# A change to a kernel

A Trainium2 kernel in Tile for eight cores. Each change is traced through the code before it is run; then its result is given, and at the end why.

## The inputs

From the reference program:

~~~python
D_MODEL = 1024
BATCH = 1
SEQ = 256
DEPTH = 2
GRID_W = 64
CTX_LEN = 256
N_MIXERS = 2
N_HYENA = (DEPTH + N_MIXERS - 1) // N_MIXERS
N_MLSTM = DEPTH // N_MIXERS
N_SUB = 3
N_MOD = 3 * N_SUB
D_FF = 2816
NORM_EPS = 1e-6
POS_BASE = 10000.0
HY_ORDER = 2
HY_SHORT = 3
HY_EMB = 33
HY_BANDS = (HY_EMB - 1) // 2
HY_FILT_HIDDEN = 64
HY_DECAY_SLOW = -math.log(1e-2) / 1.5
HY_DECAY_FAST = -math.log(1e-2) / 0.3
ML_INNER = 2 * D_MODEL
ML_HEADS = 4
ML_HEAD_DIM = ML_INNER // ML_HEADS
ML_QKV_BLOCK = 4
ML_CONV = 3
ML_CHUNK = 64
ML_NORM_EPS = 1e-5
ML_FGATE_BIAS_LO = 3.0
ML_FGATE_BIAS_HI = 6.0
kernel_name = 'hyena_mlstm_macaron_dit'
~~~

## The kernel

This version passes the check below. Parts that the changes do not touch are left out, as marked.

~~~python
import math
import numpy as np
import ml_dtypes
from concourse import mybir
import concourse.bass as bass
ACT = mybir.ActivationFunctionType
ALU = mybir.AluOpType
AX = mybir.AxisListType
ET = mybir.EngineType
BF = mybir.dt.bfloat16
F32 = mybir.dt.float32
A8 = ("core_a", "core_b", "hbm")
A4 = ("core_a", "core_b")
RG = [list(range(8))]
def input_shard_spec():
    return {
# ... lines 17 to 29 left out
        "ml_conv_b": (None, A4),
        "ml_norm_g": (None, A4),
        "ml_skip": (None, A4),
# ... lines 33 to 39 stand in the diff
    d, n = 1024, 256
    quarter = d // 4
    omega = 1.0 / (10000.0 ** (np.arange(quarter, dtype=np.float64) / quarter))
# ... lines 43 to 47 left out
    emb = np.concatenate([np.broadcast_to(re[:, None], (rows, 64, d // 2)),
                          np.broadcast_to(ce[None], (rows, 64, d // 2))], -1).reshape(n, d)
    t["pos"] = np.concatenate([emb.T, np.tile(np.eye(128), (8, 1))], 1).astype(np.float32)
    tt = np.arange(n, dtype=np.float64)
# ... lines 52 to 57 stand in the diff
    th = 2 * math.pi * np.outer(tt, f) / 512
    C = np.cos(th)
    S = np.sin(th)
    ny = (-1.0) ** tt
    SI = -S.copy()
    SI[:, 0] = ny
    dft = np.concatenate([C, SI], 1)
# ... lines 65 to 77 left out
    for half in range(2):
# ... lines 79 to 83 left out
    sel = np.zeros((32, 2, 34), np.float32)
# ... lines 85 to 90 left out
    s2 = np.zeros((2, 258), np.float32)
    s2[0, 0:128] = 1
    s2[1, 128:256] = 1
# ... lines 94 to 100 stand in the diff
    nc = tc.nc
    V, SC, PE, GP, SP = nc.vector, nc.scalar, nc.tensor, nc.gpsimd, nc.sync
    T = {k: nc.inline_tensor(v, name="tbl_" + k) for k, v in _tables().items()}
    pid = nc.partition_id(engines=[ET.SP, ET.DVE])
    head = pid // 2
    half = pid % 2
    SYNC = mybir.DependencyInfo(mybir.DependencyClass.Sync, mybir.DependencyReason.DATA)
    MS = {ET.PE, ET.SP, ET.Activation, ET.DVE}
    with tc.manual_schedule(engines=MS), tc.sbuf_pool(name="const", bufs=1) as cp, tc.sbuf_pool(name="work", bufs=2) as wk, \
# ... lines 110 to 117 stand in the diff
            return pt.tile(shape, dt, name=name, tag="tr")
        clk = {"t": 0.0, "last": None, "bytes": 0.0}
        def mm(out, lhsT, rhs, start, stop, n):
# ... lines 121 to 127 stand in the diff
            for _ in range(min(n, len(pending))):
                if pending[0][2] and pending[0][2] not in passed:
                    return
                key, fn, _ = pending.pop(0)
                clk["bytes"] += max(SIZE.get(key, 0.27), 0.1)
                d = fn()
                if inst is not None:
                    tc.add_manual_dep(d.ins, inst.ins.name, SYNC, reason="pace")
# ... lines 136 to 139 left out
        def load(key, out, in_, after=None):
            pending.append((key, lambda: dma(out, in_, SIZE.get(key, 0.27), 1.1), after))
        recent = []
        def dma(out, in_, size=0.0, limit=None):
            d = SP.dma_start(out=out, in_=in_)
            if limit:
                tot = size
                for q, n in reversed(recent):
                    tot += n
                    if tot > limit:
                        tc.add_manual_dep(d.ins, q.ins.name, SYNC, reason="depth")
                        break
            recent.append((d, size))
            return d
        cs = ct([128, 2], BF, "cs")
        ada = [ct([128, 9216], BF, "ada")] * 2
        idb = ct([128, 128], BF, "idb")
        vp = ct([67, 128], BF, "vp")
        xs = ct([128, 2, 2, 128], BF, "xs")
        posid = ct([128, 384], F32, "posid")
        posr = posid[:, 0:256]
        idf = posid[:, 256:384]
        wi = [ct([128, 2, 8, 352], BF, "wi%d" % i) for i in range(2)] * 2
        wo = [ct([128, 3, 1024], BF, "wo%d" % i) for i in range(2)] * 2
# ... lines 164 to 166 left out
        fv = ct([64, 4], BF, "fv")
        feats = ct([33, 256], F32, "feats")
# ... lines 169 to 181 stand in the diff
        msk = ct([128, 2, 256], BF, "msk")
        sel = ct([32, 2, 34], F32, "sel")
        s2 = ct([2, 258], F32, "s2")
        bgi = ct([2, 1], BF, "bgi")
        bgf = ct([34, 1], BF, "bgf")
# ... lines 187 to 199 stand in the diff
        dma(fv[:, 2:4], ins["hy_f_freq"][0].rearrange("o k -> k o"))
        dma(xs[:, 1], ins["ctx"][0].rearrange("(i p) f -> p i f", p=128))
        dma(fw2b[:], ins["hy_f_w2"][0])
# ... lines 203 to 217 left out
        for g in range(2):
            for h in range(2):
                load("wi0", *q_wi(0, g, h))
            if g == 0:
                load("fl", w3[0:64], ins["hy_f_w3"][0].rearrange("k (j n) -> k j n", n=1024)[:, :, sl])
                load("fl", w3[64:65], ins["hy_f_b3"].rearrange("o (j n) -> o j n", n=1024)[:, :, sl])
        q_wo(0)
# ... lines 225 to 231 stand in the diff
        load("vp", vp[28:31, :], ins["hy_b_in"].rearrange("o (j n) -> (o j) n", n=1024)[:, sl])
        load("vp", vp[31:34, :], ins["hy_conv_b"].rearrange("o (j n) -> (o j) n", n=1024)[:, sl])
        load("vp", vp[34:43, :], ins["hy_conv_w"].rearrange("o w (j n) -> (o w j) n", n=1024)[:, sl])
        load("vp", vp[43:55, :], ins["ml_conv_w"].rearrange("o w (t n) -> (o w t) n", n=128))
        load("vp", vp[55:59, :], ins["ml_conv_b"].rearrange("o (t n) -> (o t) n", n=128))
        load("vp", vp[59:63, :], ins["ml_norm_g"].rearrange("o (t n) -> (o t) n", n=128))
        load("vp", vp[63:67, :], ins["ml_skip"].rearrange("o (t n) -> (o t) n", n=128))
# ... lines 239 to 245 stand in the diff
        q_ffn(1)
        for j in range(9):
            load("ada1", ada[1][:, 1024 * j:1024 + 1024 * j], ins["ada_w"][1][:, 1024 * j:1024 + 1024 * j], "m0")
        q_ffn(2)
        load("mlc", bdm[:], T["bdm"][:].rearrange("p (a b) -> p a b", b=4))
        for i, nm in enumerate(("ml_w_q", "ml_w_k", "ml_w_v")):
# ... lines 252 to 258 left out
        load("mlc", bgi[:], bg[:, 0, bass.ds(head, 1)])
        load("mlc", bgf[32:34, :], bg[:, 1, bass.ds(head, 1)])
        usrc = ins["ml_w_up"][0].rearrange("(k p) n -> p k n", p=128)
# ... lines 262 to 268 stand in the diff
        mhalf = ct([128, 2], F32, "mhalf")
        V.memset(mhalf[:], -0.5)
        def xchg(stream, parts):
            outs_ = [p[0] for p in parts]
            with tc.collective(replica_groups=RG, shared_outs=outs_, sems=len(parts), stream=stream) as cc:
                incs = []
                for s, (o, i, kw) in zip(cc.sems, parts):
                    incs.append(cc.remote_dma_broadcast_einops(o, i, remote_sem=s, **kw))
                for s, inc, (o, i, kw) in zip(cc.sems, incs, parts):
                    cc.wait_inc(s, inc, acquire=[o])
        def copy_any(i, out, in_):
            if i % 2:
                return SC.copy(out=out, in_=in_)
            return V.tensor_copy(out=out, in_=in_)
# ... lines 283 to 289 stand in the diff
            return vt2[:, r:r + n]
        def ada_send(l, c0, n, key):
            need(key)
            p = mm_ps("adap")
            pv = p[:, 0:n * 16].rearrange("p (n s c) -> p n s c", s=8, c=2)
# ... lines 295 to 317 left out
        CI = {"L": 0, "C": 1}
        hs = {}
        G = {}
# ... lines 321 to 369 stand in the diff
            def gv(f, g):
# ... lines 371 to 377 stand in the diff
                M = 128 if f < 2 else 96
                pp = [pre[f], gv(f, 1)] if first else [gv(f, 0), gv(f, 1)]
# ... lines 380 to 413 stand in the diff
            fvf = ct([64, 4], F32, "fvf")
            V.tensor_copy(out=fvf[:], in_=fv[:])
# ... lines 416 to 424 left out
            for layer in range(2):
# ... lines 426 to 436 left out
                if layer == 0:
                    h1 = ct([64, 256], F32, "h1f")
                    SC.activation(h1[:], w[:], ACT.Sin)
                    cur, wgt = h1, w2f
                else:
# ... lines 442 to 449 stand in the diff
                V.tensor_tensor(out=hk[:, t].rearrange("p a n -> p (a n)"), in0=p[:], in1=hc["wins"][t][:], op=ALU.mult)
            for o in range(2):
# ... lines 452 to 454 left out
            ks = ct([128, 2, 2, 2, 128], BF, "ks")
# ... lines 456 to 493 left out
            dgh = ct([128, 3, 3, 128], BF, "dgh")
# ... lines 495 to 497 left out
            cbn = ct([128, 2], F32, "cbn")
            V.tensor_tensor(out=cbn[:], in0=vcol(31, 2), in1=nrm[:], op=ALU.mult)
# ... lines 500 to 509 stand in the diff
            rs = rstd(nm, sr)
            xp = wt([128, 3, 258], BF, "hxp" + nm)
            GP.memset(xp[:, :, 0:1], 0.0)
            GP.memset(xp[:, :, 257:258], 0.0)
            bt = wt([128, 3], F32, "hbt" + nm)
# ... lines 515 to 547 left out
            for o in range(2):
# ... lines 549 to 576 left out
                py = mm_ps("py")
# ... lines 578 to 581 left out
                zn = wt([128, 256], BF, "zn" + nm)
                V.tensor_tensor(out=zn[:], in0=a[:], in1=xo[:, o], op=ALU.mult)
                z = zn[:]
            zg = wt([128, 8, 256], BF, "rv" + nm)
            xchg(nm, [(zg[:], z, dict(repeat="R p f -> S p R f"))])
            ensure("m0c")
# ... lines 588 to 593 stand in the diff
                mm(po[:, 0:256], hwo[:, k, :], zg[:, k, :], k == 0, k == 7, 256)
            h2 = wt([128, 256], F32, "h" + nm)
# ... lines 596 to 601 stand in the diff
            for i in range(3):
                for t in range(4):
                    V.tensor_tensor(bd[:, i, t], wqr[:, i, t].unsqueeze(1).to_broadcast([128, 32, 4]), bdm[:], op=ALU.mult)
            dgm = ct([128, 4, 3, 128], BF, "dgm")
# ... lines 606 to 608 left out
            xm = ct([128, 4, 2, 258], BF, "xm", "hwi")
# ... lines 610 to 626 left out
            for hf in range(2):
                V.tensor_scalar(out=gw[:, :, :, hf, :], in0=gp[:, 0:128].rearrange("p (a di h) -> p a h di", a=8, h=4), scalar1=0.5, scalar2=None, op0=ALU.mult)
            bgif = ct([2, 1], F32, "bgif")
# ... lines 630 to 645 stand in the diff
            def up(t):
                p = ps_[t] = mm_ps("xm")
                for k in range(8):
                    mm(p[:, 0:257], wup[:, 0, k, 128 * t:128 * t + 128], ev[:, k, 0:257], k == 0, k == 7, 257)
            def evac(t):
                p = ps_[t]
                bt = wt([128, 1], F32, "mbt" + nm)
                V.tensor_copy(out=bt[:], in_=p[:, 256:257])
                t1 = wt([128, 256], BF, "t1" + nm)
                V.tensor_tensor(out=t1[:], in0=p[:, 0:256], in1=rb[:], op=ALU.mult)
                SC.activation(xm[:, t, b, 1:257], t1[:], ACT.Identity, bias=bt[:])
            def conv(t):
                q = mm_ps("mcv")
                for w in range(3):
                    mm(q[:, 0:256], dgm[:, t, w, :], xm[:, t, b, w:w + 256], w == 0, w == 2, 256)
                SC.activation(xc[:, t, 256 * b:256 * b + 256], q[:, 0:256], ACT.Silu, bias=vcol(55 + t))
            up(0)
            up(1)
            rb = ml["rb" + nm] = bcast(nm, rs)
            evac(0)
            evac(1)
            yield 0
            up(2)
            evac(2)
            conv(0)
            yield 0
            up(3)
            evac(3)
# ... lines 674 to 681 stand in the diff
                yield from gen
            ensure("m0a" if nm == "L" else "hC")
            pq = payload(nm, G["gs00"], G["m0a"][:, 0, c:c + 1])
            yield 0.9
            yield from ffn(nm, 0, *pq, lambda: (ensure("m0b"), G["g00"][:, c:c + 1])[1])
            pq = payload(nm, G["gs01"], G["m0b"][:, 1, c:c + 1])
# ... lines 688 to 690 left out
            pq = payload(nm, G["gs02"], G["m0c"][:, 1, c:c + 1])
# ... lines 692 to 700 left out
        done = set()
        def background():
# ... lines 703 to 766 left out
            yield ("at", 65.0)
            yield from ml_prep()
# ... lines 769 to 777 stand in the diff
                del gens[n], ready[n]
                return
            ready[n] = y[1] if isinstance(y, tuple) else clk["t"] + y
            pump(None, 1000)
        def ensure(ev):
            while ev not in done:
                advance("B")
        advance("B")
# ... lines 786 to 911 stand in the diff
        V.bn_aggr(out=mv[:], in_=st6[:])
        ve = ct([128, 1], F32, "ve")
# ... lines 914 to 967 stand in the diff
~~~

## The check

Each version is built for the chip and then run in the instruction-level simulator with its race detector on. The run must end, and the outputs must be finite and agree with the reference within bounds. A version can fail by a data race, a semaphore race, a deadlock, NaN or inf, wrong values, a read of memory that it has not written, or a refusal by the build. The simulator fills memory that was never written with NaN and refuses most reads of bytes that still belong to an earlier tile. Tile gives a tile its slot at its first write; tiles of one tag take their slots in the order in which the code first writes them, while other ready work may be reordered; a deadlock over slots is found when the kernel is built.

## Change 1, to the kernel above

~~~diff
--- before.py
+++ after.py
@@ -33,7 +33,7 @@
         "ml_w_q": (None, A4, None, None),
         "ml_w_k": (None, A4, None, None),
         "ml_w_v": (None, A4, None, None),
-        "ml_w_down": (None, None, A8),
+        "ml_w_down": (None, A4, None),
     }
 def _tables():
     t = {}
@@ -52,6 +52,7 @@
     tn = tt / (n - 1)
     bands = np.linspace(1e-4, 15, 16)
     ang = (2 * math.pi / n) * tt[:, None] * bands[None]
+    t["idb"] = np.eye(128)
     t["feats"] = np.ascontiguousarray(np.concatenate([tn[:, None], np.cos(ang), -np.sin(ang)], -1).T).astype(np.float32)
     t["ntn"] = np.ascontiguousarray(-tn.reshape(2, 128).T).astype(np.float32)
     f = np.arange(256, dtype=np.float64)
@@ -94,7 +95,7 @@
     s2[0, 256] = 1
     s2[1, 257] = 1
     t["s2"] = s2
-    for k in ("dft", "kdft", "idft", "bdm", "msk"):
+    for k in ("dft", "kdft", "idft", "bdm", "idb", "msk"):
         t[k] = np.ascontiguousarray(t[k]).astype(ml_dtypes.bfloat16)
     return t
 def kernel(tc, ins, outs):
@@ -110,8 +111,14 @@
             tc.psum_pool(name="ps", bufs=6) as ps, tc.psum_pool(name="pt", bufs=2) as pt:
         def ct(shape, dt, name, tag=None):
             return cp.tile(shape, dt, name=name, tag=tag or name)
+        ONE = ("ev", "rv", "sb", "zg", "hi", "hx", "fa", "fr", "fw", "ks", "wi", "ss", "sr", "pa", "pb", "pc", "pd",
+               "za", "zn", "zt", "hb", "yf", "sq", "SD", "gs", "gr", "gf", "gi", "gl", "hf", "fo")
         def wt(shape, dt, name, bufs=None, tag=None):
-            return wk.tile(shape, dt, name=name, tag=tag or name, bufs=bufs or (1 if (tag or name)[:2] in ("ev", "rv", "sb", "zg", "hi", "hx", "fa", "fr", "fw", "ks", "wi", "ss", "sr", "pa", "pb", "pc", "pd", "za", "zn", "zt", "hb", "yf", "sq") else 2))
+            if tag is None:
+                tag = name
+                if name[-1] in "PQ" and name[:-1] != "h":
+                    tag = name[:-1] + {"P": "L", "Q": "C"}[name[-1]]
+            return wk.tile(shape, dt, name=name, tag=tag, bufs=bufs or (1 if tag[:2] in ONE else 2))
         def mm_ps(name="mm"):
             return ps.tile([128, 512], F32, name=name, tag="mm")
         def tr_ps(shape, dt, name="tr"):
@@ -121,7 +128,7 @@
             clk["last"] = PE.matmul(out, lhsT, rhs, start=start, stop=stop)
             clk["t"] += max(n, 60) / 2100.0 + 0.003
         SIZE = {"wi0": 0.36, "wi1": 0.36, "wi2": 0.36, "wi3": 0.36, "fl": 0.05, "vp": 0.03, "mlc": 0.05,
-                "hwi": 0.5, "hwo": 0.5, "wdn": 1.0, "wup": 0.52}
+                "hwi": 0.5, "hwo": 0.5, "wdn": 0.27, "wup": 0.52}
         pending = []
         passed = set()
         def pump(inst, n=1):
@@ -169,13 +176,14 @@
         ntn = ct([128, 2], F32, "ntn")
         w3 = ct([65, 4, 128], BF, "w3")
         dcy = ct([128, 4, 128], BF, "dcy")
-        dft = ct([128, 2, 512], BF, "dft")
+        hyA = ct([128, 4096], BF, "hyA")
+        dft = hyA[:, 0:1024].rearrange("p (a b) -> p a b", a=2)
         kdft = ct([128, 2, 384], BF, "kdft")
-        idft = ct([128, 4, 256], BF, "idft")
+        idft = hyA[:, 1024:2048].rearrange("p (a b) -> p a b", a=4)
         hwi = ct([128, 3, 8, 128], BF, "hwi")
         hwo = ct([128, 8, 128], BF, "hwo")
         wup = ada[0][:, 0:8192].rearrange("p (a k n) -> p a k n", a=2, k=8)
-        wdn = ct([128, 16, 128], BF, "wdn")
+        wdn = hyA[:].rearrange("p (a b) -> p a b", a=4)
         bdm = ct([128, 32, 4], BF, "bdm")
         wqr = ct([128, 3, 4, 4], BF, "wqr")
         wgl = ct([128, 3, 4, 16], BF, "wgl")
@@ -187,13 +195,14 @@
         sl = bass.ds(pid * 128, 128)
         dma(cs[:, 0:1], ins["c"].rearrange("o k -> k o"))
         dma(cs[:, 1:2], ins["c_ctx"][:].unsqueeze(1))
+        dma(idb[:], T["idb"][:])
+        dma(xs[:, 0], ins["x"][0].rearrange("(i p) f -> p i f", p=128))
         dma(ada[0][:, 0:2048], ins["ada_w"][0][:, 0:2048])
+        dma(vp[18:24, :], ins["norm_g"].rearrange("l s n -> (l s) n"))
+        dma(vp[0:18, :], ins["ada_b"].rearrange("l (j n) -> (l j) n", n=1024)[:, sl])
+        dma(posid[:], T["pos"][sl, :])
         dma(dcy[:], ins["hy_log_decay"][0].rearrange("a b n -> (a b) n").unsqueeze(0).to_broadcast([128, 4, 128]))
         dma(ntn[:], T["ntn"][:])
-        dma(xs[:, 0], ins["x"][0].rearrange("(i p) f -> p i f", p=128))
-        dma(posid[:], T["pos"][sl, :])
-        dma(vp[18:24, :], ins["norm_g"].rearrange("l s n -> (l s) n"))
-        dma(vp[0:18, :], ins["ada_b"].rearrange("l (j n) -> (l j) n", n=1024)[:, sl])
         dma(fw1b[:], ins["hy_f_w1"][0])
         dma(feats[:], T["feats"][:])
         dma(fv[:, 0:1], ins["hy_f_b1"].rearrange("o k -> k o"))
@@ -225,7 +234,7 @@
         for j in range(2, 5):
             load("ada0a", ada[0][:, 1024 * j:1024 + 1024 * j], ins["ada_w"][0][:, 1024 * j:1024 + 1024 * j])
         load("kdft", kdft[:], T["kdft"][:].rearrange("p (a b) -> p a b", a=2))
-        load("dft", dft[:], T["dft"][:].rearrange("p (a b) -> p a b", a=2))
+        load("dft", dft, T["dft"][:].rearrange("p (a b) -> p a b", a=2))
         load("vp", vp[24:25, :], ins["final_g"][:].unsqueeze(0))
         load("vp", vp[25:26, :], ins["hy_b_out"][:, :])
         load("vp", vp[26:28, :], ins["hy_skip"][0])
@@ -239,7 +248,7 @@
         hsrc = ins["hy_w_in"][0].rearrange("(k p) n -> p k n", p=128)
         for j in range(3):
             load("hwi", hwi[:, j], hsrc[:, :, bass.ds(pid * 128 + 1024 * j, 128)])
-        load("idft", idft[:], T["idft"][:].rearrange("p (a b) -> p a b", a=4))
+        load("idft", idft, T["idft"][:].rearrange("p (a b) -> p a b", a=4))
         for j in range(5, 9):
             load("ada0b", ada[0][:, 1024 * j:1024 + 1024 * j], ins["ada_w"][0][:, 1024 * j:1024 + 1024 * j])
         load("hwo", hwo[:], ins["hy_w_out"][0].rearrange("(k p) n -> p k n", p=128))
@@ -262,7 +271,8 @@
         for j in range(2):
             for h in range(2):
                 load("wup", wup[:, j, 4 * h:4 * h + 4], usrc[:, 4 * h:4 * h + 4, bass.ds(head * 512 + 2048 * j, 512)], "m1")
-        load("wdn", wdn[:], ins["ml_w_down"][0].rearrange("(k p) n -> p k n", p=128))
+        for j in range(4):
+            load("wdn", wdn[:, j], ins["ml_w_down"][0][128 * j:128 * j + 128], "hyC")
         q_ffn(3)
         onesb = ct([128, 1], BF, "onesb")
         V.memset(onesb[:], 1.0)
@@ -283,7 +293,6 @@
         silc = ct([128, 2], BF, "silc")
         SC.activation(silc[:], onesb[:].to_broadcast([128, 2]), ACT.Silu)
         SC.activation(silc[:], cs[:], ACT.Silu)
-        V.tensor_copy(out=idb[:], in_=idf)
         vt = ct([128, 67], F32, "vt")
         vt2 = ct([128, 67], F32, "vt2")
         def vcol(r, n=1):
@@ -321,49 +330,55 @@
         def payload(nm, gs, shift):
             h = hs[nm]
             c = CI[nm]
-            pl = wt([128, 258], BF, "pl" + nm)
-            V.tensor_scalar(out=pl[:, 0:256], in0=h[:], scalar1=gs[:, c:c + 1], scalar2=None, op0=ALU.mult)
-            V.tensor_copy(out=pl[:, 256:258], in_=shift.to_broadcast([128, 2]))
-            sq = wt([128, 256], BF, "sq" + nm)
+            n = h.shape[1]
+            pl = wt([128, n + 2], BF, "pl" + nm)
+            V.tensor_scalar(out=pl[:, 0:n], in0=h[:], scalar1=gs[:, c:c + 1], scalar2=None, op0=ALU.mult)
+            V.tensor_copy(out=pl[:, n:n + 2], in_=shift.to_broadcast([128, 2]))
+            ev = wt([128, 8, n + 2], BF, "ev" + nm)
+            xchg(nm, [(ev[:], pl[:], dict(repeat="R p f -> S p R f"))])
+            sq = wt([128, n], BF, "sq" + nm)
             SC.activation(sq[:], h[:], ACT.Square)
-            return pl, sq
-        def send(nm, pl, sq):
+            return ev, sq
+        def send(nm, sq):
+            nt = sq.shape[1] // 128
             sp = tr_ps([128, 2], F32, "ssp")
-            for i in range(2):
+            for i in range(nt):
                 mm(sp[:, i:i + 1], sq[:, 128 * i:128 * i + 128], onesb[:], True, True, 1)
-            ss = wt([128, 2], F32, "ss" + nm)
-            V.tensor_copy(out=ss[:], in_=sp[:])
-            ev = wt([128, 8, 258], BF, "ev" + nm)
-            sr = wt([128, 8, 2], F32, "sr" + nm)
-            xchg(nm, [(ev[:], pl[:], dict(repeat="R p f -> S p R f")),
-                      (sr[:], ss[:], dict(repeat="R p i -> S p R i"))])
-            return ev, sr
+            ss = wt([128, nt], F32, "ss" + nm)
+            V.tensor_copy(out=ss[:], in_=sp[:, 0:nt])
+            sr = wt([128, 8, nt], F32, "sr" + nm)
+            xchg(nm + "s", [(sr[:], ss[:], dict(repeat="R p i -> S p R i"))])
+            return sr
         def rstd(nm, sr):
-            xx = wt([128, 2], F32, "xx" + nm)
+            nt = sr.shape[2]
+            xx = wt([128, nt], F32, "xx" + nm)
             V.tensor_reduce(out=xx[:], in_=sr[:].rearrange("p r i -> p i r"), axis=AX.X, op=ALU.add)
             V.tensor_scalar(out=xx[:], in0=xx[:], scalar1=1.0 / 1024, scalar2=1e-6, op0=ALU.mult, op1=ALU.add)
-            rs = wt([128, 2], F32, "rs" + nm)
-            GP.tensor_tensor(rs[:], xx[:], mhalf[:], op=ALU.pow)
+            rs = wt([128, nt], F32, "rs" + nm)
+            GP.tensor_tensor(rs[:], xx[:], mhalf[:, 0:nt], op=ALU.pow)
             return rs
         def bcast(nm, rs):
+            nt = rs.shape[1]
             bp = tr_ps([128, 256], F32, "bp")
-            for i in range(2):
+            for i in range(nt):
                 mm(bp[:, 128 * i:128 * i + 128], rs[:, i:i + 1].to_broadcast([128, 128]), idf, True, True, 512)
-            rb = wt([128, 256], F32, "rb" + nm)
-            SC.copy(out=rb[:], in_=bp[:])
+            rb = wt([128, 128 * nt], F32, "rb" + nm)
+            SC.copy(out=rb[:], in_=bp[:, 0:128 * nt])
             return rb
         def reduce_update(nm, rv, gate):
+            n = rv.shape[2]
             sp = mm_ps("sum")
             for r in range(8):
-                mm(sp[:, 0:256], idb[:], rv[:, r, :], r == 0, r == 7, 256)
-            h2 = wt([128, 256], F32, "h" + nm)
-            V.scalar_tensor_tensor(out=h2[:], in0=sp[:, 0:256], scalar=gate, in1=hs[nm][:], op0=ALU.mult, op1=ALU.add)
+                mm(sp[:, 0:n], idb[:], rv[:, r, :], r == 0, r == 7, n)
+            h2 = wt([128, n], F32, "h" + nm)
+            V.scalar_tensor_tensor(out=h2[:], in0=sp[:, 0:n], scalar=gate, in1=hs[nm][:], op0=ALU.mult, op1=ALU.add)
             hs[nm] = h2
-        def ffn(nm, i, pl, sq, gate):
-            ev, sr = send(nm, pl, sq)
-            yield 3.0
+        def ffn(nm, i, ev, sq, gate):
+            n = ev.shape[2] - 2
+            sr = send(nm, sq)
+            yield 2.3 if n == 256 else 1.6
             need("wi%d" % i)
-            hid = wt([128, 3, 256], BF, "hid" + nm)
+            hid = wt([128, 3, n], BF, "hid" + nm)
             rs = rstd(nm, sr)
             rb = None
             first = i == 0 and nm == "L"
@@ -371,7 +386,7 @@
                 M = 128 if f < 2 else 96
                 p = mm_ps("gv")
                 for k in range(8):
-                    mm(p[0:M, 0:257], wi[i][:, g, k, 128 * f:128 * f + M], ev[:, k, 0:257], k == 0, k == 7, 257)
+                    mm(p[0:M, 0:n + 1], wi[i][:, g, k, 128 * f:128 * f + M], ev[:, k, 0:n + 1], k == 0, k == 7, n + 1)
                 return p
             pre = [gv(f, 0) for f in range(3)] if first else None
             for f in range(3):
@@ -380,34 +395,37 @@
                 if f == 0:
                     rb = bcast(nm, rs)
                 bb = wt([128, 2], F32, "bb" + nm)
-                t1 = wt([128, 256], BF, "t1" + nm)
-                t2 = wt([128, 256], BF, "t2" + nm)
-                sg = wt([128, 256], BF, "sg" + nm)
-                V.tensor_copy(out=bb[0:M, 0:1], in_=pp[0][0:M, 256:257])
-                V.tensor_tensor(out=t1[0:M], in0=pp[0][0:M, 0:256], in1=rb[0:M], op=ALU.mult)
+                t1 = wt([128, n], BF, "t1" + nm)
+                t2 = wt([128, n], BF, "t2" + nm)
+                sg = wt([128, n], BF, "sg" + nm)
+                V.tensor_copy(out=bb[0:M, 0:1], in_=pp[0][0:M, n:n + 1])
+                V.tensor_tensor(out=t1[0:M], in0=pp[0][0:M, 0:n], in1=rb[0:M], op=ALU.mult)
                 SC.activation(sg[0:M], t1[0:M], ACT.Silu, bias=bb[0:M, 0:1])
-                V.tensor_copy(out=bb[0:M, 1:2], in_=pp[1][0:M, 256:257])
-                V.tensor_tensor(out=t2[0:M], in0=pp[1][0:M, 0:256], in1=rb[0:M], op=ALU.mult)
+                V.tensor_copy(out=bb[0:M, 1:2], in_=pp[1][0:M, n:n + 1])
+                V.tensor_tensor(out=t2[0:M], in0=pp[1][0:M, 0:n], in1=rb[0:M], op=ALU.mult)
                 V.scalar_tensor_tensor(out=hid[0:M, f, :], in0=t2[0:M], scalar=bb[0:M, 1:2], in1=sg[0:M], op0=ALU.add, op1=ALU.mult)
                 yield 0
             need("wo%d" % i)
-            sb = wt([128, 8, 256], BF, "sb" + nm)
-            ob = [mm_ps("wo") for _ in range(4)]
+            sb = wt([128, 8, n], BF, "sb" + nm)
+            per = 512 // n
+            nb = 8 // per
+            ob = [mm_ps("wo") for _ in range(nb)]
             def wmm(m, f):
                 M = 128 if f < 2 else 96
-                mm(ob[m // 2][:, 256 * (m % 2):256 * (m % 2) + 256], wo[i][0:M, f, 128 * m:128 * m + 128], hid[0:M, f, :], f == 0, f == 2, 256)
-            for b in range(4):
+                mm(ob[m // per][:, n * (m % per):n * (m % per) + n], wo[i][0:M, f, 128 * m:128 * m + 128], hid[0:M, f, :], f == 0, f == 2, n)
+            for b in range(nb):
                 for f in range(2):
-                    wmm(2 * b, f)
-            for b in range(4):
-                wmm(2 * b, 2)
-                for f in range(3):
-                    wmm(2 * b + 1, f)
-                copy_any(b, sb[:, 2 * b:2 * b + 2, :], ob[b][:].rearrange("p (a b) -> p a b", a=2))
+                    wmm(per * b, f)
+            for b in range(nb):
+                wmm(per * b, 2)
+                for j in range(1, per):
+                    for f in range(3):
+                        wmm(per * b + j, f)
+                copy_any(b, sb[:, per * b:per * b + per, :], ob[b][:].rearrange("p (a b) -> p a b", a=per))
             passed.add("%s%d" % (nm, i))
-            rv = wt([128, 8, 256], BF, "rv" + nm)
+            rv = wt([128, 8, n], BF, "rv" + nm)
             xchg(nm, [(rv[:], sb[:], dict(rearrange="R p S f -> S p R f"))])
-            yield 3.2
+            yield 3.0 if n == 256 else 2.2
             reduce_update(nm, rv, gate())
         hc = {}
         def filters():
@@ -442,8 +460,8 @@
                     SC.activation(h2a[0:64, :], w[:], ACT.Sin)
                 yield 2.5
             need("kdft")
-            hk = ct([128, 2, 4, 128], BF, "hk")
-            hsq = ct([128, 2, 4, 128], BF, "hsq")
+            hk = hyA[:, 2048:3072].rearrange("p (a b c) -> p a b c", a=2, b=4)
+            hsq = hyA[:, 3072:4096].rearrange("p (a b c) -> p a b c", a=2, b=4)
             for t in range(2):
                 p = mm_ps("flt3")
                 mm(p[:], h2a[:, 128 * t:128 * t + 128], w3[:].rearrange("k j n -> k (j n)"), True, True, 512)
@@ -500,10 +518,10 @@
             skp = ct([128, 2], F32, "skp")
             V.tensor_tensor(out=skp[:], in0=vcol(26, 2), in1=inv[:], op=ALU.mult)
             hc.update(dgh=dgh, cbn=cbn, skp=skp)
-        def hyena(nm, pl, sq):
+        def hyena(nm, ev, sq):
             c = CI[nm]
-            ev, sr = send(nm, pl, sq)
-            yield 3.0
+            sr = send(nm, sq)
+            yield 2.3
             ensure("hy")
             need("hwi")
             kf, nrm, dgh, cbn, skp = (hc[k] for k in ("kf", "nrm", "dgh", "cbn", "skp"))
@@ -588,6 +606,7 @@
             hb = wt([128, 256], F32, "hb" + nm)
             SC.activation(hb[:], hs[nm][:], ACT.Identity, bias=G["gb1"][:, c:c + 1])
             yield 2.9
+            passed.add("hy" + nm)
             need("hwo")
             po = mm_ps("hout")
             for k in range(8):
@@ -596,6 +615,11 @@
             V.scalar_tensor_tensor(out=h2[:], in0=po[:, 0:256], scalar=G["g01"][:, c:c + 1], in1=hb[:], op0=ALU.mult, op1=ALU.add)
             hs[nm] = h2
         ml = {}
+        xc = ct([128, 4, 512], BF, "xc")
+        kk = ct([128, 4, 512], BF, "kk")
+        vv = ct([128, 4, 512], BF, "vv")
+        qq = ct([128, 4, 128], BF, "qq")
+        MM = ct([2, 2, 512], F32, "MM")
         def ml_prep():
             need("mlc")
             bd = ct([128, 3, 4, 32, 4], BF, "bd")
@@ -630,16 +654,21 @@
             V.tensor_copy(out=bgif[:], in_=bgi[:])
             bgff = ct([34, 1], F32, "bgff")
             V.tensor_copy(out=bgff[32:34, :], in_=bgf[32:34, :])
-            xc = ct([128, 4, 512], BF, "xc")
-            ml.update(bdf=bdf, gw=gw, dgm=dgm, xm=xm, xc=xc, bgif=bgif, bgff=bgff)
-        def ml_stream(nm, pl, sq):
+            fc = ct([2, 512], F32, "fc", "e1")
+            gg = ct([2, 512], F32, "gg", "hwo")
+            one2 = ct([2, 256], F32, "one2", "h1f")
+            V.memset(one2[:], 1.0)
+            ml.update(fc=fc, gg=gg, one2=one2)
+            ml.update(bdf=bdf, gw=gw, dgm=dgm, xm=xm, bgif=bgif, bgff=bgff)
+        def ml_stream(nm, ev, sq):
             c = CI[nm]
             b = 1 - c
-            ev, sr = send(nm, pl, sq)
-            yield 3.0
+            sr = send(nm, sq)
+            yield 2.3
             ensure("ml")
             need("wup")
-            xm, xc, dgm = ml["xm"], ml["xc"], ml["dgm"]
+            xm, dgm, bdf = ml["xm"], ml["dgm"], ml["bdf"]
+            gwf = ml["gw"][:].rearrange("p a h f d -> p a (h f d)")
             rs = rstd(nm, sr)
             ml["ev" + nm] = ev
             ps_ = {}
@@ -674,8 +703,81 @@
             conv(1)
             yield 0
             conv(2)
-            yield 0.5
+            yield 0.7
             conv(3)
+            if nm == "L":
+                uo = ct([128, 8, 129], BF, "uo", "dgh")
+                V.tensor_copy(out=uo[:, :, 0:128], in_=ev[:, :, bass.ds(half * 128, 128)])
+                V.tensor_copy(out=uo[:, :, 128:129], in_=ev[:, :, 256:257])
+                ro = ct([128, 128], F32, "ro")
+                V.tensor_copy(out=ro[:], in_=rb[:, bass.ds(half * 128, 128)])
+            yield 0.7
+            gps = mm_ps("gates")
+            for t in range(4):
+                mm(gps[0:32, 0:256], gwf[:, t], xc[:, t, 256 * b:256 * b + 256], t == 0, False, 256)
+                mm(gps[0:32, 0:256], gwf[:, 4 + t], xm[:, t, b, 1:257], False, t == 3, 256)
+            gsn = wt([32, 256], F32, "gsn")
+            V.tensor_copy(out=gsn[:], in_=gps[0:32, 0:256])
+            grv = wt([32, 256], F32, "grv")
+            xchg("A", [(grv[:], gsn[:], dict(rearrange="R (S g) f -> S (R g) f"))])
+            if nm == "L":
+                xco = ct([128, 4, 128], BF, "xco")
+                V.tensor_copy(out=xco[:], in_=xc[:, :, bass.ds(half * 128 + 256, 128)])
+                sx = ct([128, 4, 128], BF, "sx")
+                sz = ct([128, 4, 128], BF, "sz")
+                for t in range(4):
+                    p = mm_ps("pzz")
+                    for k in range(8):
+                        mm(p[:, 0:129], wup[:, 1, k, 128 * t:128 * t + 128], uo[:, k, :], k == 0, k == 7, 129)
+                    bt = wt([128, 1], F32, "zbt")
+                    V.tensor_copy(out=bt[:], in_=p[:, 128:129])
+                    t1 = wt([128, 128], BF, "zt1")
+                    V.tensor_tensor(out=t1[:], in0=p[:, 0:128], in1=ro[:], op=ALU.mult)
+                    SC.activation(sz[:, t], t1[:], ACT.Silu, bias=bt[:])
+                pq = mm_ps("pq")
+                for t in range(4):
+                    mm(pq[:, 128 * t:128 * t + 128], bdf[:, 0, t], xco[:, t], True, True, 128)
+                SC.copy(out=qq[:].rearrange("p t n -> p (t n)"), in_=pq[:])
+            else:
+                yield 2.0
+            for t in range(4):
+                p = mm_ps("pk")
+                mm(p[:, 0:256], bdf[:, 1, t], xc[:, t, 256 * b:256 * b + 256], True, True, 256)
+                SC.copy(out=kk[:, t, 256 * b:256 * b + 256], in_=p[:, 0:256])
+            if nm == "C":
+                yield 0
+            gates(b, grv)
+            for st in range(2):
+                p = mm_ps("pv")
+                for t in range(4):
+                    mm(p[:, 128 * t:128 * t + 128], xm[:, t, b, 1 + 128 * st:129 + 128 * st], bdf[:, 2, t], True, True, 128)
+                SC.copy(out=vv[:, 2 * b + st], in_=p[:])
+            if nm == "L":
+                for t in range(4):
+                    V.tensor_scalar(out=sx[:, t], in0=xco[:, t], scalar1=vcol(63 + t), scalar2=None, op0=ALU.mult)
+                V.tensor_tensor(out=sx[:], in0=sx[:], in1=sz[:], op=ALU.mult)
+                for t in range(4):
+                    V.tensor_scalar(out=sz[:, t], in0=sz[:, t], scalar1=vcol(59 + t), scalar2=None, op0=ALU.mult)
+                ml.update(sx=sx, sz=sz)
+        def gates(b, grv):
+            n0 = 256 * b
+            fc, gg, one2 = ml["fc"], ml["gg"], ml["one2"]
+            gt = mm_ps("gt")
+            mm(gt[0:34, 0:256], sel[:, 0], grv[:], True, False, 1024)
+            mm(gt[0:34, 0:256], sel[:, 1], grv[:, ::-1], False, True, 1024)
+            fa = wt([2, 256], F32, "gfa", tag="fa")
+            SC.activation(fa[:], gt[32:34, 0:256], ACT.Abs, bias=ml["bgff"][32:34, :])
+            SC.activation(fa[:], fa[:], ACT.Exp, scale=-1.0)
+            SC.activation(fa[:], fa[:], ACT.Ln, bias=1.0)
+            fr = wt([2, 256], F32, "gfr", tag="fr")
+            V.tensor_scalar(out=fr[:], in0=gt[32:34, 0:256], scalar1=ml["bgff"][32:34, :], scalar2=0.0, op0=ALU.add, op1=ALU.min)
+            gi = wt([2, 256], F32, "gi", tag="fr2")
+            V.tensor_scalar(out=gi[:], in0=gt[0:2, 0:256], scalar1=ml["bgif"][:], scalar2=None, op0=ALU.add)
+            lf = wt([2, 256], F32, "glf", tag="fw")
+            V.tensor_tensor(out=lf[:], in0=fr[:], in1=fa[:], op=ALU.subtract)
+            V.tensor_tensor_scan(fc[:, n0:n0 + 256], one2[:, 0:256], lf[:], fc[:, 255:256] if b else 0.0, op0=ALU.mult, op1=ALU.add)
+            V.tensor_tensor(out=gg[:, n0:n0 + 256], in0=gi[:], in1=fc[:, n0:n0 + 256], op=ALU.subtract)
+            V.tensor_tensor_scan(MM[:, 0, n0:n0 + 256], gg[:, n0:n0 + 256], gg[:, n0:n0 + 256], MM[:, 0, 255:256] if b else 0.0, op0=ALU.max, op1=ALU.max)
         def stream(nm):
             c = CI[nm]
             def run(gen):
@@ -769,9 +871,10 @@
             done.add("ml")
         gens = {"L": stream("L"), "C": stream("C"), "B": background()}
         ready = {"L": 5.9, "C": 10.0, "B": 0.0}
-        ORDER = "LCB"
+        steps = {"L": 0, "C": 0, "B": 0}
         def advance(n):
             clk["t"] = max(clk["t"], ready[n])
+            steps[n] += 1
             try:
                 y = next(gens[n])
             except StopIteration:
@@ -786,126 +889,63 @@
         clk["t"] = 5.9
         ready["B"] = 6.5
         while "L" in gens or "C" in gens:
-            cand = [n for n in ORDER if n in gens]
-            n = min(cand, key=lambda n: (max(ready[n], clk["t"]), ORDER.index(n)))
-            if n == "B" and len(cand) > 1:
-                pass
+            cand = list(gens)
+            n = min(cand, key=lambda n: (max(ready[n], clk["t"] + 0.3), n == "B", steps[n]))
             advance(n)
-        xm, xc, bdf, gw, bgif, bgff = (ml[k] for k in ("xm", "xc", "bdf", "gw", "bgif", "bgff"))
-        evL, rbL = ml["evL"], ml["rbL"]
-        kk = ct([128, 4, 512], BF, "kk")
-        vv = ct([128, 4, 512], BF, "vv")
         m1, gs12, g12 = G["m1"], G["gs12"], G["g12"]
-        gps = mm_ps("gates")
-        gwf = gw[:].rearrange("p a h f d -> p a (h f d)")
-        for t in range(4):
-            PE.matmul(gps[0:32, :], gwf[:, t], xc[:, t, :], start=(t == 0), stop=False)
-            PE.matmul(gps[0:32, :].rearrange("p (b n) -> p b n", b=2), gwf[:, 4 + t], xm[:, t, :, 1:257], start=False, stop=(t == 3))
-        gsn = ct([32, 512], F32, "gsn", "dft")
-        V.tensor_copy(out=gsn[:], in_=gps[0:32, :])
-        grv = ct([32, 512], F32, "grv", "idft")
-        xchg("A", [(grv[:], gsn[:], dict(rearrange="R (S g) f -> S (R g) f"))])
-        uo = ct([128, 8, 129], BF, "uo", "dgh")
-        V.tensor_copy(out=uo[:, :, 0:128], in_=evL[:, :, bass.ds(half * 128, 128)])
-        V.tensor_copy(out=uo[:, :, 128:129], in_=evL[:, :, 256:257])
-        ro = ct([128, 128], F32, "ro")
-        V.tensor_copy(out=ro[:], in_=rbL[:, bass.ds(half * 128, 128)])
-        xco = ct([128, 4, 128], BF, "xco")
-        V.tensor_copy(out=xco[:], in_=xc[:, :, bass.ds(half * 128 + 256, 128)])
-        qq = ct([128, 4, 128], BF, "qq")
-        pq = mm_ps("pq")
-        for t in range(4):
-            PE.matmul(pq[:, 128 * t:128 * t + 128], bdf[:, 0, t], xco[:, t], start=True, stop=True)
-        V.tensor_copy(out=qq[:].rearrange("p t n -> p (t n)"), in_=pq[:])
-        for t in range(4):
-            p = mm_ps("pk")
-            PE.matmul(p[:], bdf[:, 1, t], xc[:, t], start=True, stop=True)
-            copy_any(t + 1, kk[:, t], p[:])
-        S = mm_ps("S")
-        for t in range(4):
-            PE.matmul(S[:], qq[:, t], kk[:, t], start=(t == 0), stop=(t == 3))
-        for st in range(4):
-            p = mm_ps("pv")
-            for t in range(4):
-                PE.matmul(p[:, 128 * t:128 * t + 128], xm[:, t, st // 2, 1 + 128 * (st % 2):129 + 128 * (st % 2)], bdf[:, 2, t], start=True, stop=True)
-            copy_any(st, vv[:, st], p[:])
-        sz = ct([128, 4, 128], BF, "sz")
-        for t in range(4):
-            p = mm_ps("pzz")
-            for k in range(8):
-                PE.matmul(p[:, 0:129], wup[:, 1, k, 128 * t:128 * t + 128], uo[:, k, :], start=(k == 0), stop=(k == 7))
-            bt = wt([128, 1], F32, "zbt")
-            V.tensor_copy(out=bt[:], in_=p[:, 128:129])
-            t1 = wt([128, 128], BF, "zt1")
-            V.tensor_tensor(out=t1[:], in0=p[:, 0:128], in1=ro[:], op=ALU.mult)
-            SC.activation(sz[:, t], t1[:], ACT.Silu, bias=bt[:])
-        sx = ct([128, 4, 128], BF, "sx")
-        for t in range(4):
-            V.tensor_scalar(out=sx[:, t], in0=xco[:, t], scalar1=vcol(63 + t), scalar2=None, op0=ALU.mult)
-        gt = mm_ps("gt")
-        PE.matmul(gt[0:34, :], sel[:, 0], grv[:], start=True, stop=False)
-        PE.matmul(gt[0:34, :].rearrange("p (b n) -> p b n", b=2), sel[:, 1], grv[:].rearrange("p (b n) -> p b n", b=2)[:, :, ::-1], start=False, stop=True)
-        fr = wt([2, 512], F32, "fr_", tag="sbC")
-        V.tensor_scalar(out=fr[:], in0=gt[32:34, :], scalar1=bgff[32:34, :], scalar2=None, op0=ALU.add)
-        fa = wt([2, 512], F32, "fa_", tag="evC")
-        SC.activation(fa[:], fr[:], ACT.Abs)
-        SC.activation(fa[:], fa[:], ACT.Exp, scale=-1.0)
-        SC.activation(fa[:], fa[:], ACT.Ln, bias=1.0)
-        lf = ct([2, 512], F32, "lf", "hsq")
-        V.scalar_tensor_tensor(out=lf[:], in0=fr[:], scalar=0.0, in1=fa[:], op0=ALU.min, op1=ALU.subtract)
-        fc = ct([2, 512], F32, "fc", "hwo")
-        one2 = ct([2, 512], F32, "one2", "hk")
-        V.memset(one2[:], 1.0)
-        V.tensor_tensor_scan(fc[:], one2[:], lf[:], 0.0, op0=ALU.mult, op1=ALU.add)
-        gg = ct([2, 512], F32, "gg", "e1")
-        V.scalar_tensor_tensor(out=gg[:], in0=gt[0:2, :], scalar=bgif[:], in1=fc[:], op0=ALU.add, op1=ALU.subtract)
-        MM = wt([2, 2, 512], F32, "MM", tag="rvC")
-        V.tensor_tensor_scan(MM[:, 0], gg[:], gg[:], 0.0, op0=ALU.max, op1=ALU.max)
-        V.tensor_tensor(out=MM[:, 1], in0=MM[:, 0], in1=fc[:], op=ALU.add)
+        fc, gg = ml["fc"], ml["gg"]
+        V.tensor_tensor(out=MM[:, 1, 256:512], in0=MM[:, 0, 256:512], in1=fc[:, 256:512], op=ALU.add)
         mA = ct([2, 2, 128], F32, "mA")
         mB = ct([2, 2, 128], F32, "mB")
         V.tensor_copy(out=mA[:], in_=MM[:, :, bass.ds(half * 128 + 256, 128)])
         V.tensor_copy(out=mB[:], in_=MM[:, :, bass.ds(384 - half * 128, 128)][:, :, ::-1])
-        mj = tr_ps([128, 4], F32, "mj")
-        for a in range(2):
-            PE.matmul(mj[:, 2 * a:2 * a + 1], mA[:, a], s2[:, 256:257], start=True, stop=True)
-            PE.matmul(mj[:, 2 * a + 1:2 * a + 2], mB[:, a], s2[:, 257:258], start=True, stop=True)
-        nM = ct([128, 2], F32, "nM")
-        V.tensor_scalar(out=nM[:], in0=mj[:, 0:2], scalar1=-1.0, scalar2=None, op0=ALU.mult)
-        em = ct([128, 2], F32, "em")
-        SC.activation(em[:], mj[:, 2:4], ACT.Exp, scale=-1.0)
-        qn = ct([128, 2], F32, "qn")
-        sd = []
+        S = mm_ps("S")
+        for t in range(4):
+            mm(S[:], qq[:, t], kk[:, t], t == 0, t == 3, 512)
+        Dg = []
         for d in range(2):
             p = mm_ps("Dg")
             if d == 0:
-                PE.matmul(p[:], s2[:, 0:128], gg[:], start=True, stop=False)
+                mm(p[:], s2[:, 0:128], gg[:], True, False, 2048)
             else:
-                PE.matmul(p[:].rearrange("p (b n) -> p b n", b=2), s2[:, 128:256], gg[:].rearrange("p (b n) -> p b n", b=2)[:, :, ::-1], start=True, stop=False)
-            PE.matmul(p[:, 256:512], idb[:], msk[:, d], start=False, stop=True)
+                mm(p[:].rearrange("p (b n) -> p b n", b=2), s2[:, 128:256], gg[:].rearrange("p (b n) -> p b n", b=2)[:, :, ::-1], True, False, 2048)
+            mm(p[:, 256:512], idb[:], msk[:, d], False, True, 256)
+            Dg.append(p)
+        mj = tr_ps([128, 4], F32, "mj")
+        for a in range(2):
+            mm(mj[:, 2 * a:2 * a + 1], mA[:, a], s2[:, 256:257], True, True, 60)
+            mm(mj[:, 2 * a + 1:2 * a + 2], mB[:, a], s2[:, 257:258], True, True, 60)
+        nM = ct([128, 2], F32, "nM")
+        V.tensor_scalar(out=nM[:], in0=mj[:, 0:2], scalar1=-1.0, scalar2=None, op0=ALU.mult)
+        qn = ct([128, 2], F32, "qn")
+        em = ct([128, 2], F32, "em")
+        sd = []
+        for d in range(2):
             D = wt([128, 512], F32, "Dm", tag="win%d" % d)
-            SC.activation(D[:], p[:], ACT.Exp, bias=nM[:, d:d + 1])
-            o = wt([128, 512], F32, "SD", tag=("sbL", "rvL")[d])
+            SC.activation(D[:], Dg[d][:], ACT.Exp, bias=nM[:, d:d + 1])
+            if d == 0:
+                SC.activation(em[:], mj[:, 2:4], ACT.Exp, scale=-1.0)
+            o = wt([128, 512], BF, "SD%d" % d)
             V.scalar_tensor_tensor(out=o[:], in0=S[:], scalar=512.0 ** -0.5, in1=D[:], op0=ALU.mult, op1=ALU.mult, accum_out=qn[:, d:d + 1])
             sd.append(o)
-        aq = ct([128, 2], F32, "aq")
-        SC.activation(aq[:], qn[:], ACT.Abs)
         den = ct([128, 2], F32, "den")
-        V.tensor_tensor(out=den[:], in0=aq[:], in1=em[:], op=ALU.max)
+        V.scalar_tensor_tensor(out=den[:], in0=qn[:], scalar=-1.0, in1=qn[:], op0=ALU.mult, op1=ALU.max)
+        V.tensor_tensor(out=den[:], in0=den[:], in1=em[:], op=ALU.max)
         rf = ct([128, 2], F32, "rf")
         V.reciprocal(out=rf[:], in_=den[:])
-        pm1 = ct([128, 512], F32, "pm1", "kf0")
-        V.tensor_scalar(out=pm1[:], in0=sd[0][:], scalar1=rf[:, 0:1], scalar2=None, op0=ALU.mult)
-        pm = ct([128, 512], BF, "pm")
-        V.scalar_tensor_tensor(out=pm[:], in0=sd[1][:], scalar=rf[:, 1:2], in1=pm1[:], op0=ALU.mult, op1=ALU.add)
-        tp = tr_ps([128, 4, 128], BF, "pmt")
+        dg = ct([128, 2, 128], BF, "dg")
+        for d in range(2):
+            V.tensor_scalar(out=dg[:, d], in0=idb[:], scalar1=rf[:, d:d + 1], scalar2=None, op0=ALU.mult)
+        tp = mm_ps("pmt")
         for st in range(4):
-            PE.transpose(tp[:, st], pm[:, 128 * st:128 * st + 128], idb[:])
+            for d in range(2):
+                mm(tp[:, 128 * st:128 * st + 128], sd[d][:, 128 * st:128 * st + 128], dg[:, d], d == 0, d == 1, 128)
         pT = ct([128, 4, 128], BF, "pT")
-        V.tensor_copy(out=pT[:], in_=tp[:])
+        V.tensor_copy(out=pT[:, 0:2], in_=tp[:, 0:256].rearrange("p (a b) -> p a b", a=2))
+        SC.copy(out=pT[:, 2:4], in_=tp[:, 256:512].rearrange("p (a b) -> p a b", a=2))
         ph = mm_ps("ph")
         for st in range(4):
-            PE.matmul(ph[:], pT[:, st], vv[:, st], start=(st == 0), stop=(st == 3))
+            mm(ph[:], pT[:, st], vv[:, st], st == 0, st == 3, 512)
         st6 = ct([128, 6], F32, "st6")
         V.bn_stats(out=st6[:], in_=ph[:])
         mv = ct([128, 2], F32, "mv")
@@ -914,54 +954,64 @@
         V.tensor_scalar(out=ve[:], in0=mv[:, 1:2], scalar1=1e-5, scalar2=None, op0=ALU.add)
         rv_ = ct([128, 1], F32, "rv_")
         GP.tensor_tensor(rv_[:], ve[:], mhalf[:, 0:1], op=ALU.pow)
+        nmr = ct([128, 1], F32, "nmr")
+        V.scalar_tensor_tensor(out=nmr[:], in0=mv[:, 0:1], scalar=-1.0, in1=rv_[:], op0=ALU.mult, op1=ALU.mult)
         hn = ct([128, 512], BF, "hn")
-        V.tensor_scalar(out=hn[:], in0=ph[:], scalar1=mv[:, 0:1], scalar2=rv_[:], op0=ALU.subtract, op1=ALU.mult)
-        tp2 = tr_ps([128, 4, 128], BF, "hnt")
-        for t in range(4):
-            PE.transpose(tp2[:, t], hn[:, 128 * t:128 * t + 128], idb[:])
+        V.tensor_scalar(out=hn[:, 0:256], in0=ph[:, 0:256], scalar1=mv[:, 0:1], scalar2=rv_[:], op0=ALU.subtract, op1=ALU.mult)
+        SC.activation(hn[:, 256:512], ph[:, 256:512], ACT.Identity, bias=nmr[:], scale=rv_[:])
         ya = ct([128, 4, 128], BF, "ya")
-        for t in range(4):
-            V.scalar_tensor_tensor(out=ya[:, t], in0=tp2[:, t], scalar=vcol(59 + t), in1=sx[:, t], op0=ALU.mult, op1=ALU.add)
         yb = ct([128, 4, 128], BF, "yb")
-        V.tensor_tensor(out=yb[:], in0=ya[:], in1=sz[:], op=ALU.mult)
-        yg = wi[0][:].rearrange("p a k n -> p (a k n)")[:, 0:4096].rearrange("p (r t f) -> p r t f", r=8, t=4)
-        xchg("L", [(yg, yb[:], dict(repeat="R p t f -> S p R t f"))])
+        for h2 in range(2):
+            tp2 = tr_ps([128, 2, 128], BF, "hnt")
+            for t in range(2):
+                PE.transpose(tp2[:, t], hn[:, 256 * h2 + 128 * t:256 * h2 + 128 * t + 128], idb[:])
+            V.tensor_tensor(out=ya[:, 2 * h2:2 * h2 + 2], in0=tp2[:], in1=ml["sz"][:, 2 * h2:2 * h2 + 2], op=ALU.mult)
+            V.tensor_tensor(out=yb[:, 2 * h2:2 * h2 + 2], in0=ya[:, 2 * h2:2 * h2 + 2], in1=ml["sx"][:, 2 * h2:2 * h2 + 2], op=ALU.add)
         need("wdn")
-        pdn = mm_ps("pdn")
-        for h_ in range(4):
-            for t in range(4):
-                PE.matmul(pdn[:, 0:256].rearrange("p (a b) -> p a b", a=2), wdn[:, 4 * h_ + t, :], yg[:, 2 * h_:2 * h_ + 2, t, :], start=(h_ == 0 and t == 0), stop=(h_ == 3 and t == 3))
-        h2 = wt([128, 256], F32, "hL")
-        V.scalar_tensor_tensor(out=h2[:], in0=pdn[:, 0:256], scalar=m1[:, 5, 0:1], in1=hs["L"][:], op0=ALU.mult, op1=ALU.add)
-        hs["L"] = h2
-        pq = payload("L", gs12, m1[:, 6, 0:1])
-        for _ in ffn("L", 3, *pq, lambda: g12[:, 0:1]):
-            pass
-        h = hs["L"]
-        hf = ct([128, 256], BF, "hf")
-        V.tensor_scalar(out=hf[:], in0=h[:], scalar1=vcol(24), scalar2=None, op0=ALU.mult)
-        sq = ct([128, 256], BF, "sqf")
-        SC.activation(sq[:], h[:], ACT.Square)
-        sp = tr_ps([128, 2], F32, "spf")
-        for i in range(2):
-            PE.matmul(sp[:, i:i + 1], sq[:, 128 * i:128 * i + 128], onesb[:], start=True, stop=True)
-        ssf = ct([128, 2], F32, "ssf")
-        V.tensor_copy(out=ssf[:], in_=sp[:])
-        tp3 = tr_ps([128, 2, 128], BF, "fot")
-        for i in range(2):
-            PE.transpose(tp3[:, i], hf[:, 128 * i:128 * i + 128], idb[:])
-        fo = ct([128, 2, 128], BF, "fo")
-        SC.copy(out=fo[:], in_=tp3[:])
-        fg = wt([128, 8, 2, 128], BF, "fg", tag="evC")
-        sg2 = ct([128, 8, 2], F32, "sg2")
-        xchg("L", [(fg[:], fo[:], dict(repeat="R p i f -> S p R i f")),
-                   (sg2[:], ssf[:], dict(repeat="R p i -> S p R i"))])
-        xr = ct([128, 2], F32, "xr")
-        V.tensor_reduce(out=xr[:], in_=sg2[:].rearrange("p r i -> p i r"), axis=AX.X, op=ALU.add)
-        V.tensor_scalar(out=xr[:], in0=xr[:], scalar1=1.0 / 1024, scalar2=1e-6, op0=ALU.mult, op1=ALU.add)
-        rr = ct([128, 2], F32, "rr")
-        GP.tensor_tensor(rr[:], xr[:], mhalf[:], op=ALU.pow)
-        for i in range(2):
-            oo = wt([128, 8, 128], BF, "oo", tag=("sbL", "rvL")[i])
-            V.tensor_scalar(out=oo[:], in0=fg[:, :, i, :], scalar1=rr[:, i:i + 1], scalar2=None, op0=ALU.mult)
-            (SP if i == 0 else SC).dma_start(out=outs[0][0, 128 * i:128 * i + 128, :], in_=oo[:].rearrange("p r f -> p (r f)"))
+        ysb = wt([128, 8, 128], BF, "sbL")
+        for g in range(2):
+            p = mm_ps("pdn")
+            for m in range(4):
+                for t in range(4):
+                    mm(p[:, 128 * m:128 * m + 128], wdn[:, t, 512 * g + 128 * m:512 * g + 128 * m + 128], yb[:, t], t == 0, t == 3, 128)
+            copy_any(g, ysb[:, 4 * g:4 * g + 4], p[:].rearrange("p (a b) -> p a b", a=4))
+        yrv = wt([128, 8, 128], BF, "rvL")
+        xchg("A", [(yrv[:], ysb[:], dict(rearrange="R p S f -> S p R f"))])
+        CI.update({"P": 0, "Q": 0})
+        def last_half(nm, i):
+            po = mm_ps("pdo")
+            for hd in range(4):
+                mm(po[:, 0:128], idb[:], yrv[:, 2 * hd + i], hd == 0, hd == 3, 128)
+            h = wt([128, 128], F32, "h" + nm)
+            V.scalar_tensor_tensor(out=h[:], in0=po[:, 0:128], scalar=m1[:, 5, 0:1], in1=hs["L"][:, 128 * i:128 * i + 128], op0=ALU.mult, op1=ALU.add)
+            hs[nm] = h
+            pq = payload(nm, gs12, m1[:, 6, 0:1])
+            yield 0.8
+            yield from ffn(nm, 3, *pq, lambda: g12[:, 0:1])
+            h = hs[nm]
+            hf = wt([128, 128], BF, "hf" + nm)
+            V.tensor_scalar(out=hf[:], in0=h[:], scalar1=vcol(24), scalar2=None, op0=ALU.mult)
+            sq = wt([128, 128], BF, "sq" + nm)
+            SC.activation(sq[:], h[:], ACT.Square)
+            yield 0.4
+            tp3 = tr_ps([128, 128], BF, "fot")
+            PE.transpose(tp3[:], hf[:], idb[:])
+            fo = wt([128, 128], BF, "fo" + nm)
+            V.tensor_copy(out=fo[:], in_=tp3[:])
+            fg = wt([128, 8, 128], BF, "rv" + nm)
+            xchg(nm, [(fg[:], fo[:], dict(repeat="R p f -> S p R f"))])
+            sr = send(nm, sq)
+            yield 2.5
+            rr = rstd(nm, sr)
+            oo = wt([128, 8, 128], BF, "sb" + nm)
+            V.tensor_scalar(out=oo[:, 0:4], in0=fg[:, 0:4], scalar1=rr[:], scalar2=None, op0=ALU.mult)
+            SC.activation(oo[:, 4:8], fg[:, 4:8], ACT.Copy, scale=rr[:])
+            for g in range(2):
+                SP.dma_start(out=outs[0][0, 128 * i:128 * i + 128, 512 * g:512 * g + 512], in_=oo[:, 4 * g:4 * g + 4].rearrange("p r f -> p (r f)"))
+        gens.clear()
+        gens.update({"P": last_half("P", 0), "Q": last_half("Q", 1)})
+        ready = {"P": clk["t"], "Q": clk["t"]}
+        steps = {"P": 0, "Q": 0}
+        while gens:
+            n = min(gens, key=lambda n: (max(ready[n], clk["t"] + 0.3), steps[n]))
+            advance(n)
~~~

### Trace

1. Hunks in order.
- `ml_w_down` is sharded by rows over `A4`. Table `idb` is added and cast to bf16.
- `wt` gets the `ONE` list, and names ending in P or Q map to the L or C tag.
- `SIZE["wdn"]` becomes 0.27.
- `hyA` [128,4096] BF holds `dft`, `idft`, `hk`, `hsq`, and later `wdn`.
- Start DMAs are reordered, and `idb` comes by DMA.
- `wdn` becomes four loads gated on `"hyC"`.
- `payload` sends `ev` itself; `send` only sends the sums on stream `nm + "s"`. `ffn` takes width n.
- `xc`, `kk`, `vv`, `qq`, `MM` are made early. `fc`, `gg`, `one2` take tags `e1`, `hwo`, `h1f`.
- `ml_stream` takes in gates, k, v, q and z; the new `gates(b, grv)` carries scan state from block 0 to block 1.
- The scheduler key gets `steps`. The tail is split into `last_half("P", 0)` and `("Q", 1)`.

2. `wdn` shapes. The shard is 512 x 1024, so `ins["ml_w_down"][0][128 * j:128 * j + 128]` for j=0..3 gives [128,1024], the shape of `wdn[:, j]` with a=4, b=1024. `SIZE` 0.27 (MB) fits 128·1024·2 bytes.

3. Does the overlay in `hyA` lose data? `dft` is 0:1024, `idft` 1024:2048, `hk` 2048:3072, `hsq` 3072:4096: disjoint. `wdn` covers all of it and waits for `passed.add("hy" + nm)` with nm C. It also sits behind the `wup` entries, which wait for `"m1"`, as `pump` stops at `pending[0]`. L could only suffer if still in its hyena then; L starts at 5.9 against C at 10.0. Low risk, though the left-out `need` is not visible.

4. Do bank groups in `ffn` with n=128 clear each other? per=4, nb=2. Bank 0: m=0 runs f=0,1; bank 1: m=4 runs f=0,1; then m=0 f=2, m=1 f=0..2, m=2, m=3. A `start` clears the bits of the whole bank, as the Trainium skill's PSUM page says, but not the data. Only one group per bank is open at a time, and the finished ones are not added to again. The same holds for `pdn` (m by m) and `pmt` (st by st, d=0 then 1).

5. `rvL` with one buffer: `yrv` is read by both halves, and P later writes `rvP`, the same tag. P's first step yields 0.8; Q, ready at the old clock, runs its first step and its `pdo` matmuls before P reaches its `rv`. The reads precede the reuse in code order. `hP` and `hQ` keep their own tags through `name[:-1] != "h"`.

6. Algebra of the tail. `sx = skip*xco*sz`, then `sz` is scaled by norm_g, then `yb = tp2*sz + sx`; this equals the old (tp2·g + skip·x)·silu(z). `yrv[:, 2 * hd + i]` picks cores of half i, since `half = pid % 2`. `nmr` = −mean·rstd suits the Identity form. `MM[:, 1, 256:512]` is the only part of row 1 that `mA` and `mB` read (256..511). These agree.

7. Operands in `gates`: `gt[32:34]` with bias `bgff[32:34, :]` shares partitions; each VectorE instruction has at most one PSUM tensor. `grv[:, ::-1]` reverses one block of 256. Legal on the printed rules.

8. New cross-stream read: `V.tensor_tensor_scan(fc[:, n0:n0 + 256], ..., fc[:, 255:256] if b else 0.0, ...)` and `MM[:, 0, 255:256] if b else 0.0`. With `b = 1 - c`, C has b=0 and L has b=1. L reads columns 255 of `fc` and `MM`, written only by C's `gates`. Is C's call traced before L's? Tile orders accesses by the order in which the code issues them; a read issued ahead of its writer gets no dependency on it.

9. Who arrives first? Both share the yields up to the second `yield 0.7`. After it, L runs gates matmuls, `xchg`, `pzz`, `pq`, `pk` and `gates(b, grv)` with no yield. C runs its matmuls and `xchg`, then `yield 2.0`, then `pk`, then `if nm == "C": yield 0`, then `gates`. C needs three advances after that point where L needs one.

10. The picker: `min(cand, key=lambda n: (max(ready[n], clk["t"] + 0.3), n == "B", steps[n]))`. When both are ready, the stream with fewer steps goes and a tie goes to L, first in `gens`. Say both hold s steps after the last `yield 0.7`. If L is picked, its scan is issued at once. If C is picked, it sets ready to t+2.0, and L, ready sooner, is picked next. In either case L's scan precedes C's `gates`. For the good order C must be about three steps ahead.

11. Can C lead by that much? L starts at 5.9, C at 10.0. The step rule lets C catch up to equality, and after that they alternate; exchange waits are equal in length for both. At a `wo` step L waits 3.0 while C spends about 3 µs of PE time on its own `wo`, so L is ready again as C begins waiting. Nothing printed holds L back: no `ensure` or `passed` test stands between its `xchg("A", ...)` and `gates`. Part of `stream` is left out, so a delay there cannot be excluded.

12. What L then reads: `ml_prep` only allocates `fc` and `gg`; its `V.memset` covers `one2` alone. `MM` is a fresh `ct` tile with no earlier write. `fc` sits in tag `e1`, so column 255 holds unwritten bytes or bytes of the tile before. The scan would read memory that was not written, and any NaN from it would run on through `fc`, `gg`, `MM`.

13. The remaining places. `uo` on tag `dgh` and `gg` on `hwo` are first written in the mLSTM stage, a whole ffn after the hyena readers of the other stream; unlikely to lock. `ACT.Copy` with a pointer `scale` and the added stream names are not ruled out by anything stated.

14. Weighing: the overlay, banks, tail and slots hold. The read of `fc[:, 255:256]` and `MM[:, 0, 255:256]` by L ahead of C's write is the likely fault, on the order the picker gives; only a left-out delay in L would avert it. The forecast is a read of never-written or stale memory, with NaN as the next way it could show.

Verdict before the run: it reads memory that it has not written, or goes out of bounds (chance of passing: 35 in 100).

### Result

The version read memory that it had not written, or went out of bounds.

~~~text
concourse.bass_interp.WorkerFailure: Worker process crashed during simulation: 1 (exit code 1), 2 (exit code 1), 3 (exit code 1), 8 (exit code 1)
Worker 1 raised RuntimeError: Attempt to read data for sbuf tensor fc_1693 (id: 271) accessed memory that's potentially conflicting with
- e1_198 (line 113, id: 47)
(The other workers' errors are in this exception's `raised`, and on stderr.)
~~~

## Trying a fix

Steps 8 to 12 found it. `fc_1693` (id 271) is `fc` in tag `e1`; L's scan reads `fc[:, 255:256]` before C's `gates` writes it, so the bytes still belong to `e1_198` (line 113, id 47). `MM[:, 0, 255:256]` has the same order fault.

~~~diff
--- before.py
+++ after.py
@@ -713,4 +713,6 @@
                 V.tensor_copy(out=ro[:], in_=rb[:, bass.ds(half * 128, 128)])
             yield 0.7
+            while nm == "L" and "gatesC" not in done:
+                advance("C")
             gps = mm_ps("gates")
             for t in range(4):
@@ -748,4 +750,5 @@
                 yield 0
             gates(b, grv)
+            done.add("gates" + nm)
             for st in range(2):
                 p = mm_ps("pv")
~~~

L now advances C until C's `gates` is issued, so both carried columns have their writer first. The wait stands before L's `gsn` and `grv`: each tag has one buffer, and holding L's `grv` across C's exchange would deadlock. C seems to need nothing from L's later steps, and no PSUM tile of L is open there. The changed order could upset left-out loads, and the tail, never reached before, may hide a second fault. Chance of passing: 69 in 100.

The patched version was refused by the build.

~~~text
(TensorCopy: I-2424)Source Kernel "test_kernel:timed_kernel"File "kernel.py",line 904 [INTERNAL_ERROR] [NCC_IBIR243] Access pattern out of bounds. Pattern: [[1024,2],[512,2],[-1,128]] - Please open a support ticket at https:/issues/new. You may also be able to obtain more information using the 'XLA_IR_DEBUG' and 'XLA_HLO_DEBUG' environment variables.
~~~

### A second try, on top of the first

The read fault on `fc` is no longer reported; the build now refuses an access that the first message did not name. After the first patch, line 904 is the copy into `mB`. `[1024,2]`, `[512,2]`, `[-1,128]` are `MM`'s two partitions, its two rows and 128 reversed columns. The true accesses fit: the start is column 511 or 383, the lowest column 256, the highest flat element 511 + 512 + 1024 = 2047 of 2048. The start depends on `half`, so the verifier likely bounds the backward step without its value. The line is old, but change 1 moved `MM` from tag `rvC`, sized for [128, 8, 256] BF, to its own [2, 2, 512] tile, which likely removed the room. A repair can separate the run-time offset from the reversal: a forward copy like `mA`'s, then a fixed reversal. The other printed reversals have fixed starts.

~~~diff
--- before.py
+++ after.py
@@ -902,5 +902,7 @@
         mB = ct([2, 2, 128], F32, "mB")
         V.tensor_copy(out=mA[:], in_=MM[:, :, bass.ds(half * 128 + 256, 128)])
-        V.tensor_copy(out=mB[:], in_=MM[:, :, bass.ds(384 - half * 128, 128)][:, :, ::-1])
+        mR = ct([2, 2, 128], F32, "mR", "h1f")
+        V.tensor_copy(out=mR[:], in_=MM[:, :, bass.ds(384 - half * 128, 128)])
+        V.tensor_copy(out=mB[:], in_=mR[:, :, ::-1])
         S = mm_ps("S")
         for t in range(4):
~~~

The run-time slice now steps forward, as the copy into `mA` does, and ends at flat element 2047 at most. The reversal starts at fixed column 127 of `mR`. The values are unchanged. `mR` takes tag `h1f` with 1024 bytes per partition, the size of `one2`, whose last reader is L's `gates`, so no space is added. The verifier may still reject another access of the tail, and the numerical result may not have been compared yet. Chance of passing: 80 in 100.

The patched version passed the check.

The pass confirms the order of `fc` and `MM` and that `mB` builds with the reversal apart; it was not run on a chip. The fault is cured with more order than needed. L's `pzz`, `pq` and `pk` are also issued behind C's `gates`, though they read nothing that it writes. The second try's guess that `MM`'s own tile removed the room does not fit the sizes: [128, 8, 256] BF and [2, 2, 512] F32 both take 4096 bytes per partition. That the verifier bounds the backward step without the value of `half` is a guess too, which no run tests alone. That C needs nothing from L's later steps was guessed over left-out lines.

## Why change 1 failed

A read traced before its writer is not ordered behind that writer; the rule comes from the code and the message. In the earlier kernel each of the two scans ran over all 512 columns at once, after both streams had ended.

The second fault shows a narrower rule, drawn from the build's refusal: this copy, with a backward step from a start that depends on `half`, was refused although its true addresses fit. A forward copy followed by a reversal from a fixed start passed. The same line stood in the kernel before change 1, which passed, and in change 1, which reached the simulator, so the form is not refused in every kernel. Why the build counted it as out of bounds only after the first patch is not settled, and the second patch goes around that refusal without explaining it.

A chip would compute wrong values from the first fault: L's scans would start from whatever those bytes held, and C's later write does not mend them.

The trace in hindsight. Steps 8 to 10 decided it: the only writer of column 255, then one advance for L against three for C, both of which recount correctly. Step 12 named tag `e1` as the holder of the bytes, as the message does.

Step 11 rested on the left-out part of `stream` and on a guess that the streams stay level; its 3 µs holds (24 matmuls of 256/2100 + 0.003). The result settles that nothing left out held L back long enough for C's `gates` to be issued first. Step 13 was a guess on slots, and step 3 left the `need` open; the patched version keeps both places.

Step 6 checked which columns `mA` and `mB` read, and those agree. It did not ask whether the build accepts the reversed run-time slice, which stands in the tail that step 14 counted as sound and which the build refused after the first patch. The NaN of steps 12 and 14 was not reached.

To carry over. When one of two interleaved generators reads what the other writes, as where a split scan carries its last column over, count the advances each needs to reach that line. Unless the count always puts the writer first, a line must make the reader wait until the writer has been issued. If such a wait is added and the two share a one-buffer tag, place it where the waiting generator holds no tile of that tag that it has still to read.
